# A change to a kernel

A Trainium2 kernel in raw Bass. Each change is traced through the code before it is run; then its result is given, and at the end why.

## The inputs

From the reference program:

~~~python
D_MODEL = 1024
BATCH = 1
SEQ = 512
DEPTH = 2
CHUNK = 64
HEAD_DIM = 64
A_HEADS = 8
A_LEFT_CHUNKS = 8
A_BAND = (A_LEFT_CHUNKS + 1) * CHUNK
REL_CLIP = 128
A_WIDTH = A_HEADS * HEAD_DIM
B_HEADS = 8
B_KV_HEADS = 2
B_WINDOW = 128
B_LEFT_CHUNKS = B_WINDOW // CHUNK - 1
B_BAND = (B_LEFT_CHUNKS + 1) * CHUNK
B_WIDTH = B_HEADS * HEAD_DIM
B_KV_WIDTH = B_KV_HEADS * HEAD_DIM
N_BRANCHES = 2
IN_COLS = 3 * A_WIDTH + B_WIDTH + 2 * B_KV_WIDTH + N_BRANCHES * D_MODEL
D_FF = 2816
N_EXPERTS = 8
TOP_K = 2
D_FF_EXPERT = 1408
N_DENSE = (DEPTH + 1) // 2
N_MOE = DEPTH // 2
EPS = 1e-6
NEG_INF = -1e30
kernel_name = "hybrid_chunk_relpos_swa_sink_moe"
_drawn_inputs = setup_inputs
def setup_inputs(seed: int = 0) -> dict:
    key = jax.random.key(seed)
    ks = jax.random.split(key, 20)
    def nrm(k, shape, scale):
        return jax.random.normal(k, shape, jnp.float32) * scale
    return {
        "x": nrm(ks[0], (BATCH, SEQ, D_MODEL), 1.0),
        "norm_mix": 1.0 + nrm(ks[1], (DEPTH, D_MODEL), 0.05),
        "w_in": nrm(ks[2], (DEPTH, D_MODEL, IN_COLS), D_MODEL ** -0.5),
        "b_gate": nrm(ks[3], (DEPTH, N_BRANCHES * D_MODEL), 0.1),
        "rel_bias": nrm(ks[4], (DEPTH, A_HEADS, 2 * REL_CLIP + 1), 0.1),
        "sinks": nrm(ks[5], (DEPTH, B_HEADS), 0.5),
        "w_branch_a": nrm(ks[6], (DEPTH, A_WIDTH, D_MODEL), A_WIDTH ** -0.5),
        "w_branch_b": nrm(ks[7], (DEPTH, B_WIDTH, D_MODEL), B_WIDTH ** -0.5),
        "w_out": nrm(ks[8], (DEPTH, D_MODEL, D_MODEL), D_MODEL ** -0.5),
        "norm_ffn": 1.0 + nrm(ks[9], (DEPTH, D_MODEL), 0.05),
        "ffn_w_gate": nrm(ks[10], (N_DENSE, D_MODEL, D_FF), D_MODEL ** -0.5),
        "ffn_w_up": nrm(ks[11], (N_DENSE, D_MODEL, D_FF), D_MODEL ** -0.5),
        "ffn_w_down": nrm(ks[12], (N_DENSE, D_FF, D_MODEL), D_FF ** -0.5),
        "w_router": nrm(ks[13], (N_MOE, D_MODEL, N_EXPERTS), D_MODEL ** -0.5),
        "moe_w_gate": nrm(ks[14], (N_MOE, N_EXPERTS, D_MODEL, D_FF_EXPERT), D_MODEL ** -0.5),
        "moe_w_up": nrm(ks[15], (N_MOE, N_EXPERTS, D_MODEL, D_FF_EXPERT), D_MODEL ** -0.5),
        "moe_w_down": nrm(ks[16], (N_MOE, N_EXPERTS, D_FF_EXPERT, D_MODEL), D_FF_EXPERT ** -0.5),
        "norm_final": 1.0 + nrm(ks[17], (D_MODEL,), 0.05),
    }
def setup_inputs(seed=0):
    import zlib
    import numpy as np
    out = dict(_drawn_inputs(seed))
    spreads = {}
    factors = {'b_gate': 3.989, 'rel_bias': 2.921, 'sinks': 3.804}
    for name, (base, spread) in spreads.items():
        noise = np.random.default_rng([zlib.crc32(name.encode()), seed]).standard_normal(out[name].shape)
        drawn = base * np.exp(spread * noise) if base else spread * noise
        out[name] = __import__('jax').numpy.asarray(drawn.astype(out[name].dtype))
    for name, factor in factors.items():
        out[name] = (out[name] * factor).astype(out[name].dtype)
    return out
~~~

## The kernel

This version passes the check below. Parts that the changes do not touch are left out, as marked.

~~~python
from contextlib import ExitStack
import concourse.bass as bass
from concourse import mybir
F32 = mybir.dt.float32
F32R = mybir.dt.float32r
BF16 = mybir.dt.bfloat16
U32 = mybir.dt.uint32
I32 = mybir.dt.int32
ALU = mybir.AluOpType
ACT = mybir.ActivationFunctionType
AX = mybir.AxisListType
P = 128
D = 1024
T = 512
DEPTH = 2
KD = D // P
TT = T // P
HEADS = 8
HD = 64
D_FF = 2816
KF = D_FF // P
EPS = 1e-6
SCALE = HD ** -0.5
MASKED = -1e30
UNIT = 8 * P
RAW = 4
SPL = 2
N_PROJ, N_V, N_GATE, N_BR, N_OUT = 13, 5, 16, 8, 8
U_V = N_PROJ
U_GATE = U_V + N_V
U_BR = U_GATE + N_GATE
U_OUT = U_BR + N_BR
N_MIX = U_OUT + N_OUT
N_GU = 2 * KF
DOWN_TILES = (8, 8, 6)
N_DOWN = 3 * KD
N_FFN = N_GU + N_DOWN
MIX_START = (0, N_MIX + N_FFN)
FFN_START = N_MIX
STEPS = 2 * HEADS * TT
PT_BLOCKS = 10
U_ROUTER = MIX_START[1] + N_MIX
EXPERTS = 8
D_FFE = 1408
KFE = D_FFE // P
CHUNKS = (4, 4, 3)
M_RAW, M_SPL = 7, 5
M_UNITS = 8 * len(CHUNKS) + KFE
SLOTS = 2
TAIL = P // 2
CAP = P + TAIL
ROUNDS = -(-T // CAP)
LISTS = ROUNDS * EXPERTS * SLOTS
PAD_H, PAD_Y = T, 2 * T
def build_kernel(nc, xT, g_mix, w_in, b_gate, rel_ext, sinks, w_a, w_b, w_out, g_ffn, w_gu, w_down, w_router,
                 moe_gu, moe_down, g_ffn_row, g_final_row, out):
    ctx = ExitStack()
    with ctx:
        def sb(name, shape, dt=F32, where=ctx):
            return where.enter_context(nc.sbuf_tensor(name, shape, dt))
        def sem(name):
            return ctx.enter_context(nc.semaphore(name))
# ... lines 63 to 77 left out
        raw = sb("raw", [P, RAW, UNIT], F32, dense)
# ... lines 79 to 99 left out
        y_sum = sb("y_sum", [P, T], F32, attn)
# ... lines 101 to 125 left out
        before = sb("before", [P, P], BF16, routed)
# ... lines 127 to 155 left out
        def y_of(t):
            return y_in[:, t, :, :] if t < 2 else h_rows[:, 2 * (t - 2):2 * (t - 1), :]
        h_dram = nc.dram_tensor("h_dram", [T + 1, D], F32, kind="Internal").ap()
        y_dram = nc.dram_tensor("y_dram", [2 * T, D], F32, kind="Internal").ap()
        ps = ctx.enter_context(nc.psum_tensor("ps", [P, 8, T], F32))
        S_BANK, T_BANK, O_BANK, SUM_BANK = 2, 4, 6, 7
        SQ_BANK, IDLE_BANK = 2, 6
        UNIT_BANKS, LOGIT_BANK = (0, 1, 4, 5), 6
        raw_full = [sem(f"raw_full{i}") for i in range(RAW)]
        hi_ready, lo_ready = sem("hi_ready"), sem("lo_ready")
# ... lines 166 to 177 left out
        bias_in, bias_masked, bias_turned, bias_ready = sem("bias_in"), sem("bias_masked"), sem("bias_turned"), sem("bias_ready")
# ... lines 179 to 182 left out
        y_moved, y_added, y_hi_ready, y_lo_ready = sem("y_moved"), sem("y_added"), sem("y_hi_ready"), sem("y_lo_ready")
# ... lines 184 to 207 left out
        N_SMALL = 5
        def expert_units():
            for c, nb in enumerate(CHUNKS):
                for what in ("gate", "up"):
                    for j in range(4):
                        yield what, c, j, 2 * nb * P
            for f in range(KFE):
                yield "down", 0, f, D
        UNITS = list(expert_units())
        assert len(UNITS) == M_UNITS and M_UNITS % M_RAW == 0 and M_UNITS % M_SPL == 0
        CHUNK_END = {c: {w: max(u for u, x in enumerate(UNITS) if x[0] == w and x[1] == c) for w in ("gate", "up")}
                     for c in range(len(CHUNKS))}
        Y_BANKS = (6, 2)
        DOWN0 = M_UNITS - KFE
        TURN_LATER = 2
        TURN_LAST, TURN_X = DOWN0 + 2, (DOWN0 + 4, DOWN0 + 7)
        TURNED_AT = {CHUNK_END[0]["up"] + 1 + TURN_LATER: 0, CHUNK_END[1]["up"] + 1 + TURN_LATER: 1, TURN_LAST: 2}
        N_SEC = EXPERTS
        MORE_SEC = (ROUNDS - 1) * EXPERTS
        T_MOVES = 2 * len(CHUNKS) + 1
        def parts_of(hi, lo, both, sl, c0, c1):
            if sl == 0:
                return hi[:, c0:c1, :], lo[:, c0:c1, :]
            return both[:, c0:c1, 0:TAIL], both[:, c0:c1, TAIL:P]
        def used_columns(of, sl):
            return of if sl == 0 else of[:, :, 0:TAIL]
        def step(s):
            hh, qb = s // TT, s % TT
            if hh < HEADS:
                return dict(hh=hh, qb=qb, a=True, rows=HD * (hh % 2), v=hh, keys=(k_hi[:, hh, :], k_lo[:, hh, :]),
                            k0=0, nk=(qb + 1) * P)
            j, g = (hh - HEADS) // 2, hh % 2
            k0 = max(qb - 1, 0) * P
            return dict(hh=hh, qb=qb, a=False, rows=HD * g, v=HEADS + g, head=j + 4 * g, keys=(kb_hi[:, g, :], kb_lo[:, g, :]),
                        k0=k0, nk=(qb + 1) * P - k0)
        def own_blocks(s):
            st = step(s)
            nb, q = st["nk"] // P, s % 2
            if st["qb"] < 2:
                return slice(q, q + 7 * (nb - 1) + 1, 7)
            b = 2 + 2 * (st["k0"] // P - (0 if st["a"] else 1)) + q
            return slice(b, b + 2 * (nb - 1) + 1, 2)
        def pair_products(p):
            if p % 2 == 0:
                return [(0, 0, 0, 2), (1, 8, 1, 1)]
            if step(2 * p)["a"]:
                return [(0, 2, 2, 2), (1, 4, 2, 2), (2, 6, 2, 2), (3, 9, 3, 1)]
            return [(2, 4, 2, 2), (1, 2, 2, 1), (3, 7, 3, 1)]
        def split_of(n, c0, c1):
            return w_hi[:, n % SPL, c0:c1], w_lo[:, n % SPL, c0:c1]
        def gain_of(j):
            return j // 2 + DEPTH * (j % 2)
        def x_bank(t):
            return (0, 4)[t % 2]
        def unit_bank(u):
            return UNIT_BANKS[u % 4] if u < N_PROJ else u % 2
        def branch_banks(i):
            return (2, 4) if i % 2 == 0 else (6, 0)
        GATES_AT = {4 * g: g for g in range(N_GATE)}
        def halves(u):
            own, other = (slice(0, HD), slice(HD, P)), (slice(HD, P), slice(0, HD))
            if 4 <= u < 12:
                return [(own[g], q_both[:, 2 * (u - 4) + g, :], None, other[g]) for g in range(2)]
            hi, lo = (k_hi[:, 2 * u:2 * u + 2, :], k_lo[:, 2 * u:2 * u + 2, :]) if u < 4 else (kb_hi, kb_lo)
            return [(own[g], hi[:, g, :], lo[:, g, :], other[g]) for g in range(2)]
        K_UNITS = (0, 1, 2, 3, 12)
        def y_tiles(hh):
            return q_both[:, hh // 2 * 2, :], q_both[:, hh // 2 * 2 + 1, :]
        block = ctx.enter_context(nc.Block())
        @block.sync
        def _(sp):
            def load(n, src):
                if n >= RAW:
                    sp.wait_ge(lo_ready, n - RAW + 1)
                sp.dma_start(raw[:, n % RAW, 0:src.shape[1]], src).then_inc(raw_full[n % RAW], 16)
            def load_x(k):
                sp.dma_start(xs[:, k, :], xT[:, k, :]).then_inc(x_in[k], 16)
# ... lines 285 to 317 left out
            def expert_unit(e, u):
                what, c, j, cols = UNITS[u % M_UNITS]
                src = moe_down if what == "down" else moe_gu[c]
                row = j if what == "down" else 4 * (what == "up") + j
                sp.dma_start(m_raw[:, u % M_RAW, 0:cols], src[bass.ds(e, 1), row, :, :].rearrange("e p c -> p (e c)")
                             ).then_inc(m_full[u % M_RAW], 16)
            for u in range(M_RAW):
                expert_unit(0, u)
            def weights(first, sections):
                with sp.Fori(0, sections) as i:
                    own, following = i % EXPERTS, (i + 1) % EXPERTS
                    for u in range(M_UNITS):
                        sp.wait_ge(m_lo_ready, i * M_UNITS + (first * M_UNITS + u + 1))
                        expert_unit(own if u + M_RAW < M_UNITS else following, u + M_RAW)
# ... lines 332 to 350 left out
        def _(pool):
# ... lines 352 to 356 left out
            pool.wait_ge(const_step, 1)
            pool.affine_select(out=ident[:], in_=ident[:], compare_op=ALU.not_equal, fill=1.0, base=0,
                               pattern=[[-1, P]], channel_multiplier=1).then_inc(basics, 1)
            pool.memset(bias_t[:, :, 0:2 * P], 0.0)
            pool.memset(flip[:], 0.0).then_inc(const_step, 1)
            pool.wait_ge(const_step, 2)
            pool.affine_select(out=flip[:], in_=flip[:], compare_op=ALU.not_equal, fill=1.0, base=1 - P,
                               pattern=[[1, P]], channel_multiplier=1).then_inc(consts, 1)
            pool.iota(alibi[:], [[-1, 2 * P]], base=P, channel_multiplier=1,
                      allow_small_or_imprecise_dtypes=True).then_inc(const_step, 1)
            pool.wait_ge(const_step, 3)
            pool.memset(alibi[HD:P, 0:2 * HD], -MASKED).then_inc(const_step, 1)
            pool.wait_ge(const_step, 4)
            pool.memset(alibi[0:HD, 0:HD], -MASKED).then_inc(const_step, 1)
            pool.wait_ge(const_step, 5)
            pool.memset(alibi[0:HD, 3 * HD:4 * HD], -MASKED).then_inc(const_step, 1)
            pool.wait_ge(const_step, 6)
            pool.sem_inc(consts, 1)
            def double_keys(layer):
                for u in K_UNITS:
                    pool.wait_ge(drained_dve, layer * N_PROJ + u + 1)
                    for own, hi, lo, other in halves(u):
                        pool.dma_start(hi[other, :], hi[own, :]).then_inc(k_doubled, 16)
                        pool.dma_start(lo[other, :], lo[own, :]).then_inc(k_doubled, 16)
            for i in range(DEPTH * HEADS):
                if i % HEADS:
                    pool.wait_ge(bias_turned, i)
                else:
                    pool.wait_ge(rinv_spread, 2 * (i // HEADS) + 1)
                pool.dma_start(bias[:], bass.AP(tensor=rel_ext.tensor, offset=i * 384, ap=[[1, P], [1, 2 * P]])).then_inc(bias_in, 16)
                pool.wait_ge(bias_in, 16 * (i + 1))
                pool.memset(bias[HD:P, 3 * HD:4 * HD], MASKED).then_inc(bias_masked, 1)
                if i % HEADS == 0:
                    double_keys(i // HEADS)
            steps = [0]
            def one(ins):
                steps[0] += 1
                ins.then_inc(pool_step, 1)
                pool.wait_ge(pool_step, steps[0])
            pool.wait_ge(bias_masked, DEPTH * HEADS)
            pool.wait_ge(x_updated, 3 * KD)
            one(pool.memset(all_ones[:], 1.0))
            one(pool.memset(before[:], 1.0))
            one(pool.affine_select(out=before[:], in_=before[:], compare_op=ALU.is_gt, fill=0.0, base=0,
                                   pattern=[[1, P]], channel_multiplier=-1))
            one(pool.iota(rt[:, 0, :, :], [[0, TT], [-1, EXPERTS]], base=EXPERTS, channel_multiplier=0,
                          allow_small_or_imprecise_dtypes=True))
            one(pool.iota(rt[:, 1, :, :], [[0, TT], [SLOTS, EXPERTS]], base=0, channel_multiplier=0,
                          allow_small_or_imprecise_dtypes=True))
            for c in range(2):
                mine = slice(c * TT, (c + 1) * TT)
                one(pool.iota(entry[:, mine, 0], [[P, TT]], base=-PAD_H, channel_multiplier=1, allow_small_or_imprecise_dtypes=True))
                one(pool.iota(entry[:, mine, 1], [[2 * P, TT]], base=c - PAD_Y, channel_multiplier=2, allow_small_or_imprecise_dtypes=True))
            one(pool.iota(numbers[:], [[1, P]], base=0, channel_multiplier=0, allow_small_or_imprecise_dtypes=True))
            pool.sem_inc(route_consts, 1)
            one(pool.memset(zeros[:], 0.0))
            pool.dma_start(h_dram[T:T + 1, :], zeros[:]).then_inc(h_row_sent[0], 16)
            pool.wait_ge(rows_in, 16)
            for t in range(TT):
# ... lines 416 to 423 left out
            def where_used(p, sl, second_round, move):
                rows = (P, TAIL)[sl]
                if second_round or (p < N_SEC and sl == 0):
                    move(rows)
                    return
                used = (counts[0:1, p:p + 1], P) if p < N_SEC else (most[0:1, 0:1], CAP)
                with pool.If(pool.value_load(used[0], min_val=0, max_val=T) > used[1]):
                    move(rows)
                with pool.Else():
                    move(2)
            def gather(p, second_round=False):
                for sl in range(SLOTS):
                    def rows_in_slot(n):
                        pool.indirect_dma_start(
                            out=xg[0:n, sl, :], out_offset=None, in_=h_dram,
                            in_offset=bass.IndirectOffsetOnAxis(ap=lists[0:n, SLOTS * p + sl, 0:1], axis=0)).then_inc(xg_in[sl], 16)
                    if p == 0:
                        rows_in_slot(P)
                    else:
                        where_used(p, sl, second_round, rows_in_slot)
# ... lines 444 to 475 left out
        def _(act_):
            A = act_
            def split_hi(n, cols=UNIT):
                A.wait_ge(raw_full[n % RAW], 16 * (n // RAW + 1))
                if n >= SPL:
                    A.wait_ge(unit_done, n - SPL + 1)
                A.activation(split_of(n, 0, cols)[0], raw[:, n % RAW, 0:cols], ACT.Copy).then_inc(hi_ready, 1)
            def square(i, k):
                if i < KD:
                    A.wait_ge(x_in[k], 16)
                else:
                    A.wait_ge(x_updated, i - KD + 1)
                if i >= 2:
                    A.wait_ge(summed, i - 1)
                A.activation(ps[:, SQ_BANK + i % 2, :], xs[:, k, :], ACT.Square).then_inc(squared, 1)
            def warm_root():
                A.activation(warm[:], eps[:], ACT.Sqrt)
            def root(j):
                A.wait_ge(mean_ready, j + 1)
                A.activation(root_[:], ps[:, SUM_BANK, 0:TT], ACT.Sqrt, bias=eps[:, 0:1]).then_inc(norm_root, 1)
            def bias_tile(H, bank):
                layer, hh = H // (2 * HEADS), H % (2 * HEADS)
                if hh < HEADS:
                    A.wait_ge(bias_turned, layer * HEADS + hh + 1)
                    A.activation(bias_t[:, H % 2, 2 * P:], ps[:, bank, 2 * P:], ACT.Identity,
                                 bias=nfar[:, layer, hh:hh + 1]).then_inc(bias_ready, 1)
                else:
                    A.activation(bias_t[:, H % 2, 2 * P:], alibi[:], ACT.Copy,
                                 scale=-2.0 ** -(step(TT * hh)["head"] + 1)).then_inc(bias_ready, 1)
            def x_copy(t):
                A.wait_ge(x_turned, t + 1)
                rows = ps[:, x_bank(t):x_bank(t) + 2, :].rearrange("p b c -> p (b c)")
                A.activation(x_rows[:, t, :], rows, ACT.Copy)
                A.activation(h_rows[:, t, :], rows, ACT.Copy, scale=rinv[:, 3, t:t + 1]).then_inc(x_copied, 1)
            def h_split_hi(i):
                j, k = i // KD, i % KD
                if j == 0:
                    A.wait_ge(x_in[k], 16)
                    if k == 0:
                        A.wait_ge(gains_in, 16)
                else:
                    A.wait_ge(x_updated, i - KD + 1)
                    if i == KD:
                        A.wait_ge(gains_in, 32)
                A.activation(h_hi[:, k, :], xs[:, k, :], ACT.Copy, scale=gains[:, gain_of(j), k:k + 1]).then_inc(h_hi_ready, 1)
            def spread_rms(j):
                A.wait_ge(rinv_spread, j + 1)
                A.activation(rms_inv[:], ps[:, SUM_BANK, :], ACT.Copy).then_inc(rms_ready, 1)
            A.wait_ge(basics, 1)
            warm_root()
# ... lines 526 to 533 left out
            for layer in range(DEPTH):
# ... lines 535 to 552 left out
                for u in range(N_V + 1):
# ... lines 554 to 557 left out
                    if u >= 1:
                        i = layer * N_V + u - 1
                        A.wait_ge(vT_turned, i + 1)
                        A.activation(v_both[:, :, 2 * (u - 1):2 * u, 0:HD],
                                     ps[:, T_BANK + i % 2, :].rearrange("p (t h c) -> p t h c", h=2, c=HD),
                                     ACT.Copy).then_inc(v_hi_ready, 1)
                if layer == 0:
                    A.wait_ge(consts, 4)
                bias_tile(layer * 2 * HEADS, O_BANK)
                for tick in range(STEPS + 6):
                    if 2 <= tick < STEPS + 2:
# ... lines 569 to 571 left out
                            bias_tile(layer * 2 * HEADS + st["hh"] + 1, T_BANK + s % 2)
                        if s >= 4:
                            A.wait_ge(pv_done, s // 2 - 1)
                        A.activation(pT_hi[:, own_blocks(tick - 2), :],
                                     ps[:, T_BANK + s % 2, 0:st["nk"]].rearrange("p (b c) -> p b c", c=P),
                                     ACT.Copy).then_inc(pT_hi_ready, 1)
                    if tick < STEPS:
                        s, st = layer * STEPS + tick, step(tick)
                        A.wait_ge(nmax_ready, s + 1)
                        c = s % 4
                        if not st["a"]:
                            A.activation(stat[:, 3, c:c + 1], sink[:, layer, st["head"]:st["head"] + 1], ACT.Exp,
                                         bias=stat[:, 1, c:c + 1]).then_inc(sink_exp, 1)
                        A.activation(probs[:, s % 2, 0:st["nk"]], ps[:, S_BANK + s % 2, 0:st["nk"]], ACT.Exp, scale=-1.0,
                                     bias=stat[:, 1, c:c + 1], accum_out=stat[:, 2, c:c + 1]).then_inc(exp_ready, 1)
                    if (tick - 4) in GATES_AT:
                        g = GATES_AT[tick - 4]
                        n = n0 + U_GATE + g
                        A.wait_ge(unit_done, n + 1)
                        split_hi(n + 2)
                    if (tick - 6) in GATES_AT:
                        g = GATES_AT[tick - 6]
                        A.wait_ge(gate_scaled, layer * N_GATE + g + 1)
                        A.activation(gates[:, g, :], gates[:, g, :], ACT.Tanh, scale=0.5,
                                     bias=bg[:, layer, g:g + 1]).then_inc(drained_act, 1)
                    if tick >= 8 and tick % 4 == 0:
                        hh = (tick - 8) // 4
                        H = layer * 2 * HEADS + hh
                        st = step(4 * hh)
                        r = st["rows"]
                        A.wait_ge(pv_done, 2 * (H + 1))
                        A.activation(y_other[r:r + HD, :], ps[HD - r:P - r, O_BANK + hh % 2, :], ACT.Copy).then_inc(y_moved, 1)
                    if tick >= 9 and tick % 4 == 1:
                        hh = (tick - 9) // 4
                        H = layer * 2 * HEADS + hh
                        r = step(4 * hh)["rows"]
                        A.wait_ge(y_added, H + 1)
                        A.activation(y_tiles(hh)[0][r:r + HD, :], y_sum[r:r + HD, :], ACT.Copy).then_inc(y_hi_ready, 1)
                for i in range(N_BR // 2):
                    n = n0 + U_BR + 2 * i
                    A.wait_ge(unit_done, n + 1)
                    split_hi(n + 2)
                    A.wait_ge(unit_done, n + 2)
                    split_hi(n + 3)
                    for mm in range(2):
                        m = layer * KD + 2 * i + mm
                        A.wait_ge(merged32, m + 1)
                        A.activation(merged[:, 2 * (2 * i + mm), :], probs[:, 0, :], ACT.Copy, scale=0.5).then_inc(merged_hi, 1)
                last = n0 + N_MIX
                warm_root()
                for u in range(N_OUT):
                    n = n0 + U_OUT + u
                    A.wait_ge(unit_done, n + 1)
                    if layer == 0 or n + 2 <= last:
                        split_hi(n + 2)
                    square((norm_i + 1) * KD + u, u)
                    h_split_hi((norm_i + 1) * KD + u)
                root(norm_i + 1)
                if layer == 0:
                    split_hi(FFN_START + 2)
                    spread_rms(norm_i + 1)
                    for u in range(N_GU):
# ... lines 634 to 641 left out
                        else:
                            A.wait_ge(act_ready, f + 1)
                            A.activation(a_hi[:, f, :], act[:, f % 2, :], ACT.Copy).then_inc(a_hi_ready, 1)
                    warm_root()
                    for u in range(N_DOWN):
# ... lines 647 to 657 left out
            A.wait_ge(unit_done, U_ROUTER + 1)
            A.activation(logits_T, ps[:, LOGIT_BANK, :], ACT.Copy).then_inc(logits_ready, 1)
            A.wait_ge(rinv_ready, 4)
            for t in range(TT):
# ... lines 662 to 664 left out
            def expert_hi(full, u):
                A.wait_ge(m_full[u % M_RAW], full)
                cols = UNITS[u % M_UNITS][3]
                A.activation(m_hi[:, u % M_SPL, 0:cols], m_raw[:, u % M_RAW, 0:cols], ACT.Copy).then_inc(m_hi_ready, 1)
            def turned_x(done, sl):
                for hb in range(2):
                    A.wait_ge(xt_turned, done + (2 * sl + hb + 1))
                    A.activation(parts_of(xt_hi, xt_lo, xt_both, sl, 4 * hb, 4 * hb + 4)[0],
                                 used_columns(ps[:, hb, :].rearrange("p (k c) -> p k c", c=P), sl), ACT.Copy).then_inc(xt_hi_ready, 1)
            for u in range(M_SPL):
                expert_hi(16, u)
            turned_x(0, 0)
            turned_x(0, 1)
            def passes(first, sections, always_both):
                with A.Fori(0, sections) as i:
                    def pass_of(slots):
                        def moved(half, of):
                            A.activation(m_other[:, half, 0:of.shape[1]], of, ACT.Copy).then_inc(tail_moved, 1)
                        A.activation(warm[:], eps[:], ACT.Silu)
                        for u in range(M_UNITS):
# ... lines 685 to 702 left out
                            if u in TURNED_AT:
                                c = TURNED_AT[u]
                                nb = CHUNKS[c]
                                for sl in range(slots):
                                    A.wait_ge(at_turned, i * 6 + (6 * first + SLOTS + 2 * c + sl + 1))
                                    A.activation(parts_of(at_hi, at_lo, at_both, sl, 4 * c, 4 * c + nb)[0],
                                                 used_columns(ps[:, 4 + sl, 0:nb * P].rearrange("p (k c) -> p k c", c=P), sl),
                                                 ACT.Copy).then_inc(at_hi_ready, SLOTS // slots)
                            if u in TURN_X:
                                turned_x(i * 4 + 4 * (first + 1), TURN_X.index(u))
                        A.wait_ge(stage_free, i * SLOTS + (SLOTS * first + 1))
                        A.activation(y_stage[:, 0, :], ps[:, Y_BANKS[0]:Y_BANKS[0] + 2, :].rearrange("p b c -> p (b c)"),
                                     ACT.Copy).then_inc(y_copied, SLOTS // slots)
                        if slots > 1:
                            A.activation(m_other[:].rearrange("p b c -> p (b c)"),
                                         ps[TAIL:P, Y_BANKS[1]:Y_BANKS[1] + 2, :].rearrange("p b c -> p (b c)"),
                                         ACT.Copy).then_inc(tail_moved, 1)
                        else:
                            A.sem_inc(tail_moved, T_MOVES)
# ... lines 722 to 733 left out
            for t in range(TT):
# ... lines 735 to 738 left out
                if 1 <= t <= 2:
                    A.wait_ge(inv_ready, t)
                    A.activation(x_rows[:, t - 1, :], x_rows[:, t - 1, :], ACT.Copy, scale=r1[:, 6, t - 1:t]).then_inc(scaled, 1)
        @block.vector
        def _(V):
            def split_lo(n, cols=UNIT):
                V.wait_ge(hi_ready, n + 1)
                hi, lo = split_of(n, 0, cols)
                V.tensor_tensor(lo, raw[:, n % RAW, 0:cols], hi.bitcast(F32), ALU.subtract).then_inc(lo_ready, 1)
            def lo_of(out, full, hi):
                return V.tensor_tensor(out, full, hi.bitcast(F32), ALU.subtract)
            def sum_squares(i, k):
                V.wait_ge(squared, i + 1)
                if k == 0:
                    if i:
                        V.wait_ge(rinv_spread, i // KD)
                    V.tensor_copy(norm[:], ps[:, SQ_BANK + i % 2, :]).then_inc(summed, 1)
                else:
                    V.wait_ge(summed, i)
                    V.tensor_tensor(norm[:], norm[:], ps[:, SQ_BANK + i % 2, :], ALU.add).then_inc(summed, 1)
            def h_split_lo(i):
                j, k = i // KD, i % KD
                V.wait_ge(h_hi_ready, i + 1)
                V.scalar_tensor_tensor(out=h_lo[:, k, :], in0=xs[:, k, :], scalar=gains[:, gain_of(j), k:k + 1],
                                       in1=h_hi[:, k, :].bitcast(F32), op0=ALU.mult, op1=ALU.subtract).then_inc(h_lo_ready, 1)
            def rms(j):
                V.wait_ge(norm_root, j + 1)
                V.reciprocal(rinv[:, j, :], root_[:]).then_inc(rinv_ready, 1)
                if j < 3:
                    V.wait_ge(rinv_ready, j + 1)
                    V.tensor_tensor(norm[:].rearrange("p (t c) -> p t c", c=P), ident[:].unsqueeze(1).to_broadcast([P, TT, P]),
                                    rinv[:, j, :].unsqueeze(2).to_broadcast([P, TT, P]), ALU.mult).then_inc(diag_ready, 1)
            def scaled(out, bank):
                return V.tensor_tensor(out, ps[:, bank, :], rms_inv[:], ALU.mult)
            def small_consts():
                V.wait_ge(small_in, 16 * N_SMALL)
                V.tensor_scalar(bg[:], bg[:], 0.5, None, ALU.mult)
                V.tensor_scalar(nfar[:], far[:], -1.0, None, ALU.mult)
                V.tensor_scalar(nsink[:], sink[:], -1.0, None, ALU.mult).then_inc(consts, 1)
                V.wait_ge(consts, 3)
                V.scalar_tensor_tensor(out=alibi[:], in0=alibi[:], scalar=-1.0, in1=alibi[:], op0=ALU.mult,
                                       op1=ALU.max).then_inc(consts, 1)
                V.wait_ge(consts, 4)
# ... lines 782 to 789 left out
            for layer in range(DEPTH):
# ... lines 791 to 814 left out
                for u in range(N_V + 1):
# ... lines 816 to 822 left out
                    if u >= 1:
                        i = layer * N_V + u - 1
                        V.wait_ge(v_hi_ready, i + 1)
                        lo_of(v_both[:, :, 2 * (u - 1):2 * u, HD:P],
                              ps[:, T_BANK + i % 2, :].rearrange("p (t h c) -> p t h c", h=2, c=HD),
                              v_both[:, :, 2 * (u - 1):2 * u, 0:HD]).then_inc(v_lo_ready, 1)
                for tick in range(STEPS + 6):
                    if tick < STEPS:
# ... lines 831 to 833 left out
                        H = layer * 2 * HEADS + st["hh"]
# ... lines 835 to 839 left out
                    if 1 <= tick < STEPS + 1:
                        s, st = layer * STEPS + tick - 1, step(tick - 1)
                        c, nk, t = s % 4, st["nk"], probs[:, s % 2, :]
                        V.wait_ge(exp_ready, s + 1)
                        den = stat[:, 2, c:c + 1]
                        if not st["a"]:
                            V.tensor_tensor(stat[:, 4, c:c + 1], den, stat[:, 3, c:c + 1], ALU.add).then_inc(denom, 1)
                            V.wait_ge(denom, layer * STEPS // 2 + tick - STEPS // 2)
                            den = stat[:, 4, c:c + 1]
                        V.reciprocal(stat[:, 5, c:c + 1], den).then_inc(rcp_ready, 1)
                        V.wait_ge(rcp_ready, s + 1)
                        V.tensor_scalar(t[:, 0:nk], t[:, 0:nk], stat[:, 5, c:c + 1], None, ALU.mult).then_inc(probs_ready, 1)
                    if 2 <= tick < STEPS + 2:
                        s, st = layer * STEPS + tick - 2, step(tick - 2)
                        nk = st["nk"]
                        V.wait_ge(pT_hi_ready, s + 1)
                        mine = own_blocks(tick - 2)
                        lo_of(pT_lo[:, mine, :], ps[:, T_BANK + s % 2, 0:nk].rearrange("p (b c) -> p b c", c=P),
                              pT_hi[:, mine, :]).then_inc(pT_lo_ready, 1)
                    if (tick - 4) in GATES_AT:
                        g = GATES_AT[tick - 4]
                        n = n0 + U_GATE + g
                        V.wait_ge(unit_done, n + 1)
                        scaled(gates[:, g, :], n % 2).then_inc(gate_scaled, 1)
                        split_lo(n + 2)
                    if tick >= 8 and tick % 4 == 0:
                        hh = (tick - 8) // 4
                        H = layer * 2 * HEADS + hh
                        st = step(4 * hh)
                        r = st["rows"]
                        V.wait_ge(y_moved, H + 1)
                        V.tensor_tensor(y_sum[r:r + HD, :], ps[r:r + HD, O_BANK + hh % 2, :], y_other[r:r + HD, :],
                                        ALU.add).then_inc(y_added, 1)
                    if tick >= 9 and tick % 4 == 1:
                        hh = (tick - 9) // 4
                        r = step(4 * hh)["rows"]
                        y_hi, y_lo = y_tiles(hh)
                        V.wait_ge(y_hi_ready, layer * 2 * HEADS + hh + 1)
                        lo_of(y_lo[r:r + HD, :], y_sum[r:r + HD, :], y_hi[r:r + HD, :]).then_inc(y_lo_ready, 1)
                for i in range(N_BR // 2):
                    n = n0 + U_BR + 2 * i
                    split_lo(n + 2)
                    split_lo(n + 3)
                    V.wait_ge(unit_done, n + 2)
                    V.wait_ge(drained_act, N_GATE * (layer + 1))
                    for mm in range(2):
                        m = layer * KD + 2 * i + mm
                        za, zb = branch_banks(i)
                        if m:
                            V.wait_ge(merged_lo, m)
                        V.scalar_tensor_tensor(out=probs[:, 1, :], in0=gates[:, 2 * (2 * i + mm) + 1, :], scalar=1.0,
                                               in1=ps[:, zb + mm, :], op0=ALU.add, op1=ALU.mult)
                        V.scalar_tensor_tensor(out=probs[:, 0, :], in0=gates[:, 2 * (2 * i + mm), :], scalar=1.0,
                                               in1=ps[:, za + mm, :], op0=ALU.add, op1=ALU.mult).then_inc(gated, 1)
                        V.wait_ge(gated, m + 1)
                        V.tensor_tensor(probs[:, 0, :], probs[:, 0, :], probs[:, 1, :], ALU.add).then_inc(merged32, 1)
                        V.wait_ge(merged_hi, m + 1)
                        V.scalar_tensor_tensor(out=merged[:, 2 * (2 * i + mm) + 1, :], in0=probs[:, 0, :], scalar=0.5,
                                               in1=merged[:, 2 * (2 * i + mm), :].bitcast(F32), op0=ALU.mult,
                                               op1=ALU.subtract).then_inc(merged_lo, 1)
                last = n0 + N_MIX
                for u in range(N_OUT):
                    n = n0 + U_OUT + u
                    if layer == 0 or n + 2 <= last:
                        split_lo(n + 2)
                    V.wait_ge(unit_done, n + 1)
# ... lines 906 to 909 left out
                if layer == 0:
                    split_lo(FFN_START + 2)
                    V.wait_ge(rms_ready, norm_i + 2)
                    for u in range(N_GU):
# ... lines 914 to 924 left out
                        if u % 2 == 1:
# ... lines 926 to 928 left out
                            V.wait_ge(a_hi_ready, f + 1)
                            lo_of(a_lo[:, f, :], act[:, f % 2, :], a_hi[:, f, :]).then_inc(a_lo_ready, 1)
                    for u in range(N_DOWN):
                        n = FFN_START + N_GU + u
# ... lines 933 to 945 left out
            def link(ins):
                steps[0] += 1
                ins.then_inc(route_step, 1)
                V.wait_ge(route_step, steps[0])
            def each(a):
                return a.unsqueeze(2).to_broadcast([P, TT, EXPERTS])
# ... lines 952 to 957 left out
            def largest(values, chosen, top):
                link(V.tensor_reduce(top, values, AX.X, ALU.max))
                link(V.tensor_tensor(hit, values, each(top), ALU.is_equal))
                link(V.tensor_tensor(key, hit, rank8, ALU.mult))
                link(V.tensor_reduce(r1[:, 6, :], key, AX.X, ALU.max))
                link(V.tensor_tensor(chosen, key, each(r1[:, 6, :]), ALU.is_equal))
# ... lines 964 to 966 left out
            V.tensor_tensor(picks[:], first_, second, ALU.add).then_inc(picks_ready, 1)
            V.tensor_tensor(r1[:, 2, :], r1[:, 1, :], r1[:, 0, :], ALU.subtract).then_inc(gap_ready, 1)
            rank, col, row, past1, past2, past3, past4, tails, rounds, col0 = (spot[:, j, :] for j in range(10))
            link(V.tensor_tensor(of_both_e, both, twice_e.unsqueeze(1).to_broadcast([P, 2, TT, EXPERTS]), ALU.mult))
# ... lines 971 to 1004 left out
            def expert_lo(done, u):
                cols = UNITS[u % M_UNITS][3]
                V.wait_ge(m_hi_ready, done + (u + 1))
                V.tensor_tensor(m_lo[:, u % M_SPL, 0:cols], m_raw[:, u % M_RAW, 0:cols],
                                m_hi[:, u % M_SPL, 0:cols].bitcast(F32), ALU.subtract).then_inc(m_lo_ready, 1)
            def turned_x(done, sl):
                for hb in range(2):
                    V.wait_ge(xt_hi_ready, done + (2 * sl + hb + 1))
                    hi, lo = parts_of(xt_hi, xt_lo, xt_both, sl, 4 * hb, 4 * hb + 4)
                    lo_of(lo, used_columns(ps[:, hb, :].rearrange("p (k c) -> p k c", c=P), sl), hi).then_inc(xt_lo_ready, 1)
            for u in range(M_SPL):
                expert_lo(0, u)
            turned_x(0, 0)
            turned_x(0, 1)
            def passes(first, sections, always_both):
                with V.Fori(0, sections) as i:
                    def pass_of(slots):
                        moves0 = T_MOVES * first
                        for u in range(M_UNITS):
# ... lines 1024 to 1045 left out
                            if u in TURNED_AT:
                                c = TURNED_AT[u]
                                nb = CHUNKS[c]
                                for sl in range(slots):
                                    V.wait_ge(at_hi_ready, i * 6 + (6 * first + 2 * c + sl + 1))
                                    hi, lo = parts_of(at_hi, at_lo, at_both, sl, 4 * c, 4 * c + nb)
                                    lo_of(lo, used_columns(ps[:, 4 + sl, 0:nb * P].rearrange("p (k c) -> p k c", c=P), sl),
                                          hi).then_inc(at_lo_ready, SLOTS // slots)
                            if u in TURN_X:
                                turned_x(i * 4 + 4 * (first + 1), TURN_X.index(u))
# ... lines 1056 to 1090 left out
        def _(E):
            def unit_ready(n):
                E.wait_ge(lo_ready, n + 1)
            def tile_products(n, i, bank, hi, lo, first, final):
                wh, wl = split_of(n, i * P, (i + 1) * P)
                E.matmul(ps[:, bank, :], wh, hi, start=first, stop=False)
                E.matmul(ps[:, bank, :], wh, lo, start=False, stop=False)
                return E.matmul(ps[:, bank, :], wl, hi, start=False, stop=final)
            def keep_warm(n):
                for _ in range(n):
                    E.matmul(ps[:, IDLE_BANK, :], idle[:], idle[:].unsqueeze(1).to_broadcast([P, TT, P]), start=True, stop=True)
            def turn_x(t):
                if t >= 2:
                    E.wait_ge(x_copied, t - 1)
                for k in range(KD):
                    tr = E.transpose(ps[:, x_bank(t) + k // 4, (k % 4) * P:(k % 4 + 1) * P], xs[:, k, t * P:(t + 1) * P], ident[:])
                tr.then_inc(x_turned, 1)
            def mean_square(j):
                E.wait_ge(summed, (j + 1) * KD)
                for t in range(TT):
                    mm = E.matmul(ps[:, SUM_BANK, t:t + 1], norm[:, t * P:(t + 1) * P], mean_of[:], start=True, stop=True)
                mm.then_inc(mean_ready, 1)
            def spread_rinv(j):
                E.wait_ge(diag_ready, j + 1)
                E.matmul(ps[:, SUM_BANK, :], ones[:], norm[:], start=True, stop=True).then_inc(rinv_spread, 1)
            def h_part(n, bank, k, j=None):
                if j is not None:
                    E.wait_ge(h_lo_ready, j * KD + k + 1)
                return tile_products(n, k, bank, h_hi[:, k, :], h_lo[:, k, :], k == 0, k == KD - 1)
            def x_unit(n, bank):
                unit_ready(n)
                for k in range(KD):
                    mm = h_part(n, bank, k)
                mm.then_inc(unit_done, 1)
# ... lines 1125 to 1138 left out
            def turn_v(layer, u):
                i = layer * N_V + u
                E.wait_ge(vT_scaled, i + 1)
                if i >= 2:
                    E.wait_ge(v_lo_ready, i - 1)
                for t in range(TT):
                    tr = E.transpose(ps[:, T_BANK + i % 2, t * P:(t + 1) * P], probs[:, i % 2, t * P:(t + 1) * P], ident[:])
                tr.then_inc(vT_turned, 1)
            E.wait_ge(basics, 3)
            keep_warm(16)
            for layer in range(DEPTH):
# ... lines 1150 to 1186 left out
                def turn_bias(hh, bank):
                    i = layer * HEADS + hh
                    E.wait_ge(bias_masked, i + 1)
                    E.matmul(ps[:, bank, 2 * P:], flip[:], bias, start=True, stop=True).then_inc(bias_turned, 1)
                turn_bias(0, O_BANK)
                for tick in range(STEPS + 4):
# ... lines 1193 to 1215 left out
                    if tick < STEPS:
# ... lines 1217 to 1223 left out
                        E.matmul(out, q, hi[:, k0:k0 + nk], start=True, stop=False)
                        E.matmul(out, q, lo[:, k0:k0 + nk], start=False, stop=True).then_inc(scores_ready, 1)
                        gate_part(0)
                    if 4 <= tick:
# ... lines 1228 to 1232 left out
                        if half == 0:
                            E.wait_ge(pT_lo_ready, 2 * p + 2)
                            if pair % 2 == 0 and hh >= 2:
                                E.wait_ge(y_added, layer * 2 * HEADS + hh - 1)
                        for j, (kt, b, q, nq) in enumerate(products):
                            if (j >= len(products) // 2) == (half == 1):
# ... lines 1239 to 1244 left out
                    if tick < STEPS:
                        gate_part(1)
                E.wait_ge(y_lo_ready, (layer + 1) * 2 * HEADS)
                E.wait_ge(gate_scaled, (layer + 1) * N_GATE)
                for i in range(N_BR // 2):
# ... lines 1250 to 1323 left out
            def turn_rows(done, sl, p16):
                E.wait_ge(xg_in[sl], p16)
                for k in range(KD):
                    if sl and k % 4 == 0:
                        E.wait_ge(xt_lo_ready, done + (k // 4 + 1))
                    tr = E.transpose(ps[:, k // 4, (k % 4) * P:(k % 4 + 1) * P], xg[:, sl, k * P:(k + 1) * P], ident[:])
                    if k % 4 == 3:
                        tr.then_inc(xt_turned, 1)
# ... lines 1332 to 1338 left out
                        def products(out, hi, lo, both, sl, x, u, lo_col, n, start, stop):
                            wh, wl = m_hi[:, u % M_SPL, lo_col:lo_col + n], m_lo[:, u % M_SPL, lo_col:lo_col + n]
                            if sl:
                                E.matmul(out, both[:, x, :], wh, start=start, stop=False)
                                return E.matmul(out, both[:, x, :], wl, start=False, stop=stop)
                            E.matmul(out, hi[:, x, :], wh, start=start, stop=False)
                            E.matmul(out, hi[:, x, :], wl, start=False, stop=False)
                            return E.matmul(out, lo[:, x, :], wh, start=False, stop=stop)
                        def turn_act(c):
                            for sl in range(SLOTS):
                                E.wait_ge(m_act_ready, i * 6 + (6 * first + SLOTS + 2 * c + sl + 1))
                                E.wait_ge(at_lo_ready, i * 6 + (6 * first + 2 * c + sl + 1))
                                if sl < slots:
                                    for b in range(CHUNKS[c]):
                                        tr = E.transpose(ps[:, 4 + sl, b * P:(b + 1) * P], m_act[:, sl, b * P:(b + 1) * P], ident[:])
                                    tr.then_inc(at_turned, 1)
                                else:
                                    E.wait_ge(at_turned, i * 6 + (6 * first + SLOTS + 2 * c + sl))
                                    E.sem_inc(at_turned, 1)
# ... lines 1358 to 1409 left out
    A, Bw = 512, 512
# ... lines 1411 to 1417 left out
    both = lambda fn, w: f(np.stack([fn(np.asarray(w)[l]) for l in range(2)]))
# ... lines 1419 to 1428 left out
    def chunk(w, a, n):
        return w[:, :, a:a + n].reshape(8, 4, 2, 128, n).transpose(0, 1, 3, 2, 4).reshape(8, 4, 128, 2 * n)
# ... lines 1431 to 1445 left out
_OUT = (T, D)
def kernel(**inputs):
# ... lines 1448 to 1453 left out
    ap = {n: nc.dram_tensor(n, a.shape, _mybir.dt.from_np(a.dtype), kind="ExternalInput").ap() for n, a in arrays.items()}
    out = nc.dram_tensor("out", _OUT, F32, kind="ExternalOutput").ap()
# ... lines 1456 to 1460 left out
~~~

## The check

Each version is built for the chip and then run in the instruction-level simulator with its race detector on. The run must end, and the outputs must be finite and agree with the reference within bounds. A version can fail by a data race, a semaphore race, a deadlock, NaN or inf, wrong values, a read of memory that it has not written, or a refusal by the build. The simulator fills memory that was never written with NaN and refuses most reads of bytes that still belong to an earlier tile. The race detector takes semaphore waits and drains, with what follows from them, as order. Queue order serves between TensorE's matmuls and transposes, except in the row-tile case below; on another engine it does not order a compute instruction's write after an earlier compute instruction's read, whatever the distance. It also counts as data races, when nothing orders them, two engines on one PSUM bank and 32-partition quadrant, reads included; two matmuls from different row tiles of one tiling mode into one bank and quadrant; and two Pool instructions in which different Q7 cores both read or both write the same 16 partitions, the cores being counted from each operand's start partition. A wait on an engine's compute instruction covers its earlier compute instructions. Most reads of SBUF or PSUM bytes last written under another tensor's name are refused, padding included.

## Change 1, to the kernel above

~~~diff
--- before.py
+++ after.py
@@ -378,6 +378,23 @@
                     for own, hi, lo, other in halves(u):
                         pool.dma_start(hi[other, :], hi[own, :]).then_inc(k_doubled, 16)
                         pool.dma_start(lo[other, :], lo[own, :]).then_inc(k_doubled, 16)
+            def gate_lo(layer, g):
+                n = MIX_START[layer] + U_GATE + g + 2
+                hi, lo = split_of(n, 0, UNIT)
+                pool.wait_ge(hi_ready, n + 1)
+                pool.wait_ge(lo_ready, n)
+                pool.tensor_tensor(lo, raw[:, n % RAW, :], hi.bitcast(F32), ALU.subtract).then_inc(lo_ready, 1)
+                pool.wait_ge(lo_ready, n + 1)
+            def head_split(layer, hh):
+                H = layer * 2 * HEADS + hh
+                r = step(4 * hh)["rows"]
+                y_hi, y_lo = y_tiles(hh)
+                pool.wait_ge(y_added, H + 1)
+                pool.tensor_copy(y_hi[r:r + HD, :], y_sum[r:r + HD, :]).then_inc(y_hi_ready, 1)
+                pool.wait_ge(y_hi_ready, H + 1)
+                pool.tensor_tensor(y_lo[r:r + HD, :], y_sum[r:r + HD, :], y_hi[r:r + HD, :].bitcast(F32),
+                                   ALU.subtract).then_inc(y_lo_ready, 1)
+                pool.wait_ge(y_lo_ready, H + 1)
             for i in range(DEPTH * HEADS):
                 if i % HEADS:
                     pool.wait_ge(bias_turned, i)
@@ -388,6 +405,16 @@
                 pool.memset(bias[HD:P, 3 * HD:4 * HD], MASKED).then_inc(bias_masked, 1)
                 if i % HEADS == 0:
                     double_keys(i // HEADS)
+                pool.wait_ge(bias_masked, i + 1)
+                if i % HEADS >= 2:
+                    gate_lo(i // HEADS, i % HEADS - 2)
+                if i % HEADS >= 3:
+                    head_split(i // HEADS, i % HEADS - 3)
+                if i % HEADS == HEADS - 1:
+                    for j in range(HEADS - 2, 2 * HEADS):
+                        gate_lo(i // HEADS, j)
+                        head_split(i // HEADS, j - 1)
+                    head_split(i // HEADS, 2 * HEADS - 1)
             steps = [0]
             def one(ins):
                 steps[0] += 1
@@ -601,12 +628,6 @@
                         r = st["rows"]
                         A.wait_ge(pv_done, 2 * (H + 1))
                         A.activation(y_other[r:r + HD, :], ps[HD - r:P - r, O_BANK + hh % 2, :], ACT.Copy).then_inc(y_moved, 1)
-                    if tick >= 9 and tick % 4 == 1:
-                        hh = (tick - 9) // 4
-                        H = layer * 2 * HEADS + hh
-                        r = step(4 * hh)["rows"]
-                        A.wait_ge(y_added, H + 1)
-                        A.activation(y_tiles(hh)[0][r:r + HD, :], y_sum[r:r + HD, :], ACT.Copy).then_inc(y_hi_ready, 1)
                 for i in range(N_BR // 2):
                     n = n0 + U_BR + 2 * i
                     A.wait_ge(unit_done, n + 1)
@@ -861,23 +882,20 @@
                         n = n0 + U_GATE + g
                         V.wait_ge(unit_done, n + 1)
                         scaled(gates[:, g, :], n % 2).then_inc(gate_scaled, 1)
-                        split_lo(n + 2)
                     if tick >= 8 and tick % 4 == 0:
                         hh = (tick - 8) // 4
                         H = layer * 2 * HEADS + hh
                         st = step(4 * hh)
                         r = st["rows"]
                         V.wait_ge(y_moved, H + 1)
+                        if hh >= 2:
+                            V.wait_ge(y_lo_ready, H - 1)
                         V.tensor_tensor(y_sum[r:r + HD, :], ps[r:r + HD, O_BANK + hh % 2, :], y_other[r:r + HD, :],
                                         ALU.add).then_inc(y_added, 1)
-                    if tick >= 9 and tick % 4 == 1:
-                        hh = (tick - 9) // 4
-                        r = step(4 * hh)["rows"]
-                        y_hi, y_lo = y_tiles(hh)
-                        V.wait_ge(y_hi_ready, layer * 2 * HEADS + hh + 1)
-                        lo_of(y_lo[r:r + HD, :], y_sum[r:r + HD, :], y_hi[r:r + HD, :]).then_inc(y_lo_ready, 1)
                 for i in range(N_BR // 2):
                     n = n0 + U_BR + 2 * i
+                    if i == 0:
+                        V.wait_ge(lo_ready, n + 2)
                     split_lo(n + 2)
                     split_lo(n + 3)
                     V.wait_ge(unit_done, n + 2)
~~~

### Trace

1. The diff, hunk by hunk.
 - Pool helper `gate_lo(layer, g)`: waits `hi_ready`, `lo_ready`; reads `raw`, `w_hi`; writes `w_lo`; increments `lo_ready`.
 - Pool helper `head_split(layer, hh)`: waits `y_added`; reads `y_sum`; writes the two `q_both` slots of `y_tiles`; increments `y_hi_ready`, `y_lo_ready`.
 - Pool bias loop: a new wait on `bias_masked`, then calls of both helpers.
 - ACT: the y_hi copy goes, with its `y_added` wait.
 - Vector: `split_lo(n + 2)` at gates goes (`hi_ready` wait); the y_lo subtract goes (`y_hi_ready` wait); new waits on `y_lo_ready` before `y_sum` and on `lo_ready` before the branch splits.

2. Which units does Pool split? In layer 0, `n = U_GATE + g + 2` with U_GATE = 18, so g = 0 gives 20 and g = 15 gives 35. U_BR = 34, so Pool covers 20..35. Vector resumes with `split_lo(n + 2)` at n = 34, which is 36. The earlier Vector splits lie partly in left-out lines; a lead of two units over the five V units (13..17) ends at 19. No gap and no double split.

3. Can two engines' increments of `lo_ready` meet one wait? Pool's first gate split waits `lo_ready` ≥ 20, which is Vector's split of 19. Pool raises it to 21, waits for that, and goes on to 36. Vector's new `V.wait_ge(lo_ready, n + 2)` is 36 at i = 0, before it makes 37. For layer 1 the same offset is added, and `pool.wait_ge(lo_ready, n)` again takes the hand-over. Every value has one possible source.

4. Is Pool's write of `w_lo` slot n%2 safe against TensorE reading unit n-2? ACT's `split_hi(n)` waits `unit_done` ≥ n-1 before raising `hi_ready` to n+1, and Pool waits for n+1. The earlier matmuls are finished. For ACT rewriting the `w_hi` slot while Pool reads it: ACT waits for the matmuls of the unit, TensorE's `unit_ready` waits `lo_ready` ≥ n+1, and Pool's subtract makes that value. The `raw` reload waits on `lo_ready`, `n - RAW + 1`, so it also follows Pool's read.

5. Does every head and gate get its call? Iterations k = 2..7 do gates 0..5, and k = 3..7 do heads 0..4. At k = 7 the tail loop runs j = 6..15: gate 6 with head 5, up to gate 15 with head 14; then head 15 alone. That makes 16 and 16 per layer, in ascending order, so `y_hi_ready` and `y_lo_ready` reach H+1 in turn. TensorE's wait for `(layer + 1) * 2 * HEADS` is met.

6. `y_sum` overwrite. Rows alternate with hh%2, so head hh overwrites head hh-2. The new wait is `y_lo_ready` ≥ H-1, meaning heads up to H-2 are split, and its increment comes after both Pool reads. For hh = 0 and 1 of layer 1, the chain is TensorE's wait for 16 heads, then `unit_done`, then Vector's `V.wait_ge(unit_done, n + 2)` in the branch loop. Both row halves are covered.

7. ACT lost `A.wait_ge(y_added, H + 1)`. Does its write of `y_other` for head hh race with Vector's read for hh-2? ACT waits `pv_done` ≥ 2(H+1). Before that head's products TensorE executes `E.wait_ge(y_added, layer * 2 * HEADS + hh - 1)`, which is H-1, so the add for H-2 has finished. The same chain orders the PSUM reads in banks 6 and 7 before TensorE's new writes. For the first two heads of layer 1 the branch chain of step 6 serves.

8. Other order carried by the removed waits. ACT waits `nmax_ready` each tick before writing `stat` and `probs`, and `pv_done` before `pT_hi`. Vector waits `exp_ready` and `pT_hi_ready` each tick, and `unit_done` before `gates`. Before writing `probs` in the branch it has `unit_done` and `drained_act`. TensorE enters branch bank 6 after `y_lo_ready`, which follows `y_added`, which follows Vector's last O-bank read; that read follows `y_moved`. Nothing rested on the removed waits alone.

9. `y_tiles` overwrites q slots. Head 0 writes rows 0:64 of slots 0 and 1, and head 1 takes its queries from that pair. Its scores are issued at ticks 4..7. Head 0's products end at tick 7 after that tick's scores, and `pv_done` leads to `y_moved`, `y_added` and Pool. Pool writes only after its wait on `y_added`, at the end of this chain. The readers wait on `y_lo_ready`. No overwrite ahead of these score reads arises.

10. Two Pool instructions on different Q7 cores. `head_split` with r = 64 starts at partition 64, `gate_lo` at 0, and the bias memset at 64. The Trainium skill says consecutive Pool instructions are no barrier between cores (GPSIMD Engine Reference). Here the memset is followed by `pool.wait_ge(bias_masked, i + 1)`, the gate subtract by the wait for n+1, the copy by `y_hi_ready` ≥ H+1 and the last subtract by `y_lo_ready` ≥ H+1. Every pair is separated by a completion wait, the subtract's read of the just-copied `y_hi` included.

11. Deadlock. At iteration k Pool prepares bias k first, then needs `hi_ready` from ACT tick 4(k-2)+4 = 4k-4 and `y_added` of head k-3 from Vector tick 4k-4. The consumers: gate unit k is wanted by TensorE about tick 4k (`gate_part` is left out; `GATES_AT` puts its end before tick 4k+4). Bias k+1 is needed before head k+1 starts at tick 4k+4. Vector needs head k-3 split at tick 4(k-1)+8 = 4k+4. Trip k = 2: gate 0 at tick 4, used at 8. Trip k = 7: gate 5 at tick 24, head 4 at tick 24, used at 28 and 32. In the tail, gate j and head j-1 both come from tick 4j+4, while Vector's y add at that tick needs only head j-3. The last: gate 15 at tick 64, head 15 at tick 68, both inside STEPS + 6 = 70 ticks. ACT issues `split_hi` before its y move, as Pool consumes them.

12. Does the next layer hang on Pool arriving late? Iteration 8 waits `rinv_spread` ≥ 3 and then doubles keys. It starts after head 15 of layer 0, which needs no layer 1 work. Layer 1 TensorE only waits for it. No cycle.

13. Operand legality. All Pool operands are SBUF: `raw`, `w_hi`, `w_lo`, `y_sum`, `q_both`. PSUM is not touched. Input and output row ranges agree, at 0 or 64. The hi copy rounds into the tile's dtype; the declarations are left out, but `.bitcast(F32)` suggests F32R. The skill does not say how GpSimd rounds an fp32r output. The lo part is formed from the stored hi, so a different rounding direction would still be compensated.

14. Later reuse of the dense and attention memory. Pool's last reads precede its `lo_ready` and `y_lo_ready` increments, which TensorE waits for before the branch units; later owners follow through `unit_done`. Some allocation lines are left out, but the new reads end no later than points TensorE already waited for.

15. Weighing. No ordering, counting or cyclic fault was found. The riskiest new access is Vector's overwrite of `y_sum` against Pool's late read, closed by `V.wait_ge(y_lo_ready, H - 1)`. Next is the shared `lo_ready`, closed by `V.wait_ge(lo_ready, n + 2)`. What remains open is the fp32r output on Pool and the left-out gate scheduling. The forecast is a pass.

Verdict before the run: it passes the check (chance of passing: 85 in 100).

### Result

The version passed the check. It also gave the right result on a Trainium2 chip.

## Why change 1 passed

A near version failed with a data race:

~~~text
RaceCondition: Serialization hazard (Pool instruction with Q7 core 0 writing SBUF partitions 64-79 then Pool instruction with Q7 core 4 writing SBUF partitions 64-79): the earlier instruction is Pool instruction #44 and engine Pool is only synchronized with Pool instructions through #42 when the current instruction issues; two Q7 cores both reading, or both writing, the same 16 SBUF partitions at the same time can corrupt data and hang the Pool engine (seen on trn2 hardware). Make the Pool engine wait for the earlier instruction's completion before it issues the current one.
Earlier instruction:
[cut]
~~~

From that version to this one:

~~~diff
--- before.py
+++ after.py
@@ -385,4 +385,5 @@
                 pool.wait_ge(lo_ready, n)
                 pool.tensor_tensor(lo, raw[:, n % RAW, :], hi.bitcast(F32), ALU.subtract).then_inc(lo_ready, 1)
+                pool.wait_ge(lo_ready, n + 1)
             def head_split(layer, hh):
                 H = layer * 2 * HEADS + hh
@@ -394,4 +395,5 @@
                 pool.tensor_tensor(y_lo[r:r + HD, :], y_sum[r:r + HD, :], y_hi[r:r + HD, :].bitcast(F32),
                                    ALU.subtract).then_inc(y_lo_ready, 1)
+                pool.wait_ge(y_lo_ready, H + 1)
             for i in range(DEPTH * HEADS):
                 if i % HEADS:
@@ -404,4 +406,5 @@
                 if i % HEADS == 0:
                     double_keys(i // HEADS)
+                pool.wait_ge(bias_masked, i + 1)
                 if i % HEADS >= 2:
                     gate_lo(i // HEADS, i % HEADS - 2)
~~~

The easiest break is between neighbouring Pool instructions whose operands start at different partitions. The message states the rule: two Q7 cores must not both write (or both read) the same 16 partitions unless Pool waits for the earlier instruction's completion. Cores are counted from each operand's start partition. For partitions 64-79, `bias[HD:P, 3 * HD:4 * HD]` and odd heads of `head_split` (rows from 64) use core 0. `gate_lo` starts at 0 and uses core 4 there.

The near message has core 0 writing 64-79, then core 4, so a start-64 write came before `gate_lo`. The first such pair in program order is the bias memset at `i = 2` followed by `gate_lo(0, 0)`. It is the likely one, since the message names neither instruction. `gate_lo`'s entry waits, `hi_ready` and `lo_ready`, come from ACT and Vector and do not cover that memset. `pool.wait_ge(bias_masked, i + 1)` now does.

`pool.wait_ge(y_lo_ready, H + 1)` closes the same direction in the tail loop, where an odd head's subtract is followed directly by the next `gate_lo`. `pool.wait_ge(lo_ready, n + 1)` closes the opposite direction, `gate_lo` before an odd head's copy. The near version with only some of these waits: not run.

The other risk, Vector overwriting `y_sum` under Pool's late reads, is closed by `V.wait_ge(y_lo_ready, H - 1)`.

The trace in hindsight. Step 10 decided the case: it found the differing start partitions (64 for odd heads and the memset, 0 for `gate_lo`) and named the completion wait after each Pool instruction. The last step nevertheless ranked `y_sum` as the riskiest access, while the near run shows the Q7 hazard. Recounts hold: units 20..35, hand-over at 36, 16 gates and 16 heads per layer, last ticks 64 and 68 of 70.

Steps 2, 8, 9, 11 and 14 leaned partly on left-out lines, and step 13 on an inferred dtype. The simulator pass settles the build's acceptance, the `lo_ready` hand-over and the absence of a deadlock there. The separate chip run gave the right result, so Pool's rounding of the high part did not spoil it.

To carry over. When work moves onto Pool, check each pair of Pool instructions whose operands start at different partitions, and in which different Q7 cores both read or both write the same 16 partitions, for a wait that covers the earlier one's completion (its own increment or a later Pool compute instruction's) or a drain between them; waits on ACT's or Vector's increments cover it only if those increments follow from it.
